# A change to a kernel

A Trainium2 kernel in raw Bass. Each change is traced through the code before it is run; then its result is given, and at the end why.

## The inputs

From the reference program:

~~~python
D_MODEL = 1024
BATCH = 1
SEQ = 256
DEPTH = 2
DEC_BATCH = 8
DEC_SEQ = 4
PAST_LEN = 1024
PAGE_SIZE = 128
N_A_LAYERS = DEPTH // 2
N_B_LAYERS = DEPTH - N_A_LAYERS
EPS = 1e-6
NEG = -1e30
CHUNK = 128
D_AV = 2 * D_MODEL
A_GROUPS = 8
A_GROUP_DIM = D_AV // A_GROUPS
HEAD_DIM = 64
WINDOWS = (128, 512, 2048)
DILATIONS = (1, 4, 16)
N_GROUPS_B = len(WINDOWS)
HPG = 4
N_HEADS_B = N_GROUPS_B * HPG
ATT_W = N_HEADS_B * HEAD_DIM
PEER_HEADS = 8
N_KEYS = 128
N_EXPERTS = N_KEYS * N_KEYS
D_QUERY = 256
D_HALF = D_QUERY // 2
PEER_TOPK = 16
PEER_BLOCK = 256
kernel_name = "yoco_gmlp_dilated_peer_step"
_drawn_inputs = setup_inputs
def setup_inputs(seed: int = 0) -> dict:
    key = jax.random.key(seed)
    ks = jax.random.split(key, 24)
    f32 = jnp.float32
    def nrm(k, shape, scale):
        return jax.random.normal(k, shape, f32) * scale
    def gain(k, shape):
        return 1.0 + 0.05 * jax.random.normal(k, shape, f32)
    lens = [min(w, PAST_LEN) for w in WINDOWS]
    return {
        'x_prompt': nrm(ks[0], (BATCH, SEQ, D_MODEL), 1.0),
        'x_sample': nrm(ks[1], (DEC_BATCH, DEC_SEQ, D_MODEL), 1.0),
        'cache_kv_w128': nrm(ks[2], (DEC_BATCH, lens[0], 2, HPG, HEAD_DIM), 1.0),
        'cache_kv_w512': nrm(ks[3], (DEC_BATCH, lens[1], 2, HPG, HEAD_DIM), 1.0),
        'cache_kv_w2048': nrm(ks[4], (DEC_BATCH, lens[2], 2, HPG, HEAD_DIM), 1.0),
        'a_norm': gain(ks[5], (N_A_LAYERS, D_MODEL)),
        'a_w_in': nrm(ks[6], (N_A_LAYERS, D_MODEL, 2 * D_AV), D_MODEL ** -0.5),
        'a_v_norm': gain(ks[7], (N_A_LAYERS, D_AV)),
        'a_w_s': nrm(ks[8], (N_A_LAYERS, A_GROUPS, CHUNK, CHUNK), 0.5 * CHUNK ** -0.5),
        'a_b_s': 1.0 + 0.1 * jax.random.normal(ks[9], (N_A_LAYERS, A_GROUPS, CHUNK), f32),
        'a_w_out': nrm(ks[10], (N_A_LAYERS, D_AV, D_MODEL), D_AV ** -0.5),
        'kv_norm': gain(ks[11], (D_MODEL,)),
        'w_kv': nrm(ks[12], (D_MODEL, 2 * ATT_W), D_MODEL ** -0.5),
        'b_norm': gain(ks[13], (N_B_LAYERS, D_MODEL)),
        'b_w_q': nrm(ks[14], (N_B_LAYERS, D_MODEL, ATT_W), D_MODEL ** -0.5),
        'b_w_o': nrm(ks[15], (N_B_LAYERS, ATT_W, D_MODEL), ATT_W ** -0.5),
        'ffn_norm': gain(ks[16], (DEPTH, D_MODEL)),
        'peer_w_q': nrm(ks[17], (DEPTH, D_MODEL, PEER_HEADS * D_QUERY), D_MODEL ** -0.5),
        'peer_sub_keys': nrm(ks[18], (DEPTH, 2, N_KEYS, D_HALF), D_HALF ** -0.5),
        'peer_u': nrm(ks[19], (DEPTH, N_EXPERTS, D_MODEL), D_MODEL ** -0.5),
        'peer_v': nrm(ks[20], (DEPTH, N_EXPERTS, D_MODEL), PEER_HEADS ** -0.5),
        'final_norm': gain(ks[21], (D_MODEL,)),
    }
def setup_inputs(seed=0):
    import zlib
    import numpy as np
    out = dict(_drawn_inputs(seed))
    spreads = {}
    factors = {'b_norm': 3.868}
    for name, (base, spread) in spreads.items():
        noise = np.random.default_rng([zlib.crc32(name.encode()), seed]).standard_normal(out[name].shape)
        drawn = base * np.exp(spread * noise) if base else spread * noise
        out[name] = __import__('jax').numpy.asarray(drawn.astype(out[name].dtype))
    for name, factor in factors.items():
        out[name] = (out[name] * factor).astype(out[name].dtype)
    return out
~~~

## The kernel

This version passes the check below. Parts that the changes do not touch are left out, as marked.

~~~python
from contextlib import ExitStack
import numpy as np
import concourse.bass as bass
from concourse import mybir
F32 = mybir.dt.float32
F16 = mybir.dt.float16
F32R = mybir.dt.float32r
U32 = mybir.dt.uint32
ACT = mybir.ActivationFunctionType
ALU = mybir.AluOpType
AXX = mybir.AxisListType.X
P = 128
D = 1024
DC = D // P
NPROMPT, NB, NS = 256, 8, 4
NSAMP = NB * NS
T = NPROMPT + NSAMP
TILES = [(0, 128), (128, 128), (256, 32)]
EPS = 1e-6
DAV = 2 * D
FC = DAV // P
AG = 8
HP = 16
PH = 8
SH = 2
TOP = 16
NK = 128
NQ = 4
EQ = NK // NQ
GT = 8
NGG = T // GT
NX = 4
GR = NGG // 2
WINDOWS_OF_GATES = [(0, 15), (3, 15), (0, 15), (0, 15)]
LEAD = 2
RH = 2
CREDIT = 3
GATE_PARTS = 2
GATE_SCALE = 2.0 ** 14
NG, HPG, HD = 3, 4, 64
WINDOWS = (128, 512, 2048)
DILS = (1, 4, 16)
NHB = NG * HPG
AW = NHB * HD
AC = AW // P
PAST = 1024
SLOPES = [float(np.float32(2.0 ** (-8.0 * (i + 1) / NHB))) for i in range(NHB)]
CK = [128, 128, 64]
CS = [1, 4, 4]
COFF = [0, 256, 1280]
KV = 2304
SCOLS = sum(CK) + NG * NSAMP
BLK = 2048
R = 4
HBLK = BLK // 2
HI_SLOTS, LO_SLOTS = 4, 2
HI_LEAD, LO_LEAD = 3, 2
SPLIT = 7 * EQ
CCHUNKS = [(0, 1), (1, 3), (3, 6), (6, 10), (10, 14), (14, 19), (19, 25), (25, 32)]
STAGES = [("up", 1, 0, None), ("down", 0, 1, (0, [0, 1, 2], {0: [3], 1: [4, 5], 2: [6], 3: [7]})),
# ... lines 61 to 63 left out
BIG = -3.0e38
TO_ACT = [("v", 12), ("u", FC), ("q0", HP), ("s0", 9), ("U0", NK),
          ("qb", AC), ("qn", 2), ("k", AC), ("vn", 9), ("sp", 2), ("pp", 20),
          ("q1", HP), ("s1", 9), ("U1", NK)]
TO_DVE = [("na", 1), ("gate", FC), ("wo", DC), ("n0", 1), ("e0", 3), ("V0", NQ * DC),
          ("nb", 1), ("qk", 48), ("sc", 3), ("ps", 24), ("ob", DC), ("n1", 1), ("e1", 3),
          ("V1", NQ * DC), ("nf", 1)]
def due(done, of, q):
    first, last = WINDOWS_OF_GATES[q]
    return min(GR, max(0, (16 * done - first * of) * GR // ((last - first) * of)))
def gated_after(q):
    out = {h: [] for h in range(EQ + 1)}
    for it in range(2):
        for s in range(128):
            for j in range(due(s, 128, q), due(s + 1, 128, q)):
                out[16 * it + s // 8 + 1].append(GR * it + j)
    return out
def share(k, of, n):
    return k * n // of
def starts(stages):
    at, out = 0, {}
    for name, n in stages:
        out[name] = at
        at += n
    return out
def build(nc, i, o):
    A0, D0 = starts(TO_ACT), starts(TO_DVE)
    with ExitStack() as ctx:
        def sem(name):
            return ctx.enter_context(nc.semaphore(name))
        cursor = {"at": (nc.sbuf_base + 31) // 32 * 32}
        def at_address(name, at, shape, dt=F32):
            return nc.alloc_sbuf_tensor_at(name, shape, dt, offset=at)
        def place(name, shape, dt=F32):
            at = cursor["at"]
            size = int(np.prod(shape[1:])) * (2 if dt == F16 else 4)
            cursor["at"] = at + (size + 31) // 32 * 32
            return at_address(name, at, shape, dt), at
        xT, _ = place("xT", [P, DC, T])
# ... lines 103 to 107 left out
        mid, mid_at = place("mid", [P, 3 * DAV])
# ... lines 109 to 116 left out
        stat, _ = place("stat", [P, 16])
        warm, _ = place("warm", [P, 8])
        halves, _ = place("halves", [P, 2, T], F16)
        parts, _ = place("parts", [P, GATE_PARTS, T], F16)
        iota_twice, _ = place("iota_twice", [P, NK, 2], F16)
        iota_top, _ = place("iota_top", [P, TOP])
        ident, _ = place("ident", [P, P])
        ident_r, _ = place("ident_r", [NSAMP, NSAMP], F32R)
        ones, _ = place("ones", [P, P])
        gains, _ = place("gains", [P, 6, DC])
        hots, hots_at = place("hots", [P, 1664])
        work = at_address("work", hots_at, [P, 5632])
        C_hi, shared_at = place("C_hi", [P, EQ, T], F32R)
        cursor["at"] = hots_at + 4 * 5632
        hT, _ = place("hT", [P, DC, T])
        rs, _ = place("rs", [P, 3, T])
        slots, slots_at = place("slots", [P, 3, T])
        q_lo = at_address("q_lo", slots_at, [NSAMP, AW], F32R)
        skT, _ = place("skT", [P, 2, 2, NK])
        sbias, _ = place("sbias", [P, SCOLS])
        q_hi, _ = place("q_hi", [NSAMP, AW], F32R)
        cursor["at"] = max(cursor["at"], shared_at + 4 * EQ * T)
        assert cursor["at"] <= nc.sbuf_usable_end
        ps = ctx.enter_context(nc.psum_tensor("ps", [P, 8, 512], F32))
        def view(t, at, *shape, parts=P):
            n = int(np.prod(shape))
            v = t[0:parts, at:at + n]
            if len(shape) == 1:
                return v
            names = "abcd"[:len(shape)]
            return v.rearrange(f"p ({' '.join(names)}) -> p {' '.join(names)}",
                               **{c: s for c, s in zip(names, shape)})
# ... lines 149 to 161 left out
        S = view(big, EQ * T, HP, NK)
# ... lines 163 to 178 left out
        C = view(big, 0, 2, EQ, T)
        aq = view(wide, 0, AC, T)
        ak = view(wide, AC * T, AC, T)
        Sk = view(wide, 2 * AC * T, NG, P)
        Ss = view(wide, 2 * AC * T + 384, SCOLS)
        av = view(mid, 0, 3, AW)
        dist = view(mid, 2304, NG, 2, 256)
        Pps = [view(mid, 3840, NG, 256), view(work, 0, NG, 256)]
        PpTs = [view(mid, 4608, 6, P), view(work, 768, 6, P)]
        PsT = view(mid, 5376, 6, P)
        Vc = view(big, 0, NB, KV)
        Kc = Vc
        prod = view(work, 0, 16, HD)
        hkv = view(work, 1536, DC, T)
        qn = slots[0:NSAMP].rearrange("p a b -> p (a b)")[:, 0:AW]
        landed = [sem(f"landed{r}") for r in range(R)]
# ... lines 195 to 197 left out
        act_full, act_free = sem("act_full"), sem("act_free")
        dve_full, dve_free = sem("dve_full"), sem("dve_free")
# ... lines 200 to 212 left out
        exp_in, exp_out = sem("exp_in"), sem("exp_out")
        slot_ready = sem("slot_ready")
        hot_ready = sem("hot_ready")
        gate_full, gate_free = sem("gate_full"), sem("gate_free")
        dstep = sem("dstep")
        q_parts = sem("q_parts")
        samples_full, samples_out = sem("samples_full"), sem("samples_out")
        vc_loaded, dist_loaded = sem("vc_loaded"), sem("dist_loaded")
        k_landed = [sem(f"k_landed{b}") for b in range(NB)]
        k_used = sem("k_used")
        sm_in, sm_exp, sm_out = sem("sm_in"), sem("sm_exp"), sem("sm_out")
        pp_in, pp_exp, pp_out = sem("pp_in"), sem("pp_exp"), sem("pp_out")
        moved = sem("moved")
# ... lines 226 to 259 left out
        def _(pool):
# ... lines 261 to 267 left out
            pool.dma_start(wsp, i["wsp"]).then_inc(mix_loaded, 16)
            pool.dma_start(wss[0:NSAMP], i["wss"]).then_inc(mix_loaded, 16)
            pool.dma_start(maskp, i["maskp"]).then_inc(mix_loaded, 16)
            pool.dma_start(masks[0:NSAMP], i["masks"]).then_inc(mix_loaded, 16)
            def early_lower_parts(e0):
                def ring_round(it):
                    for k in range(2 * R):
                        n = e0 + k
                        pool.wait_ge(ehi_made, n + 1 if it is None else it * (2 * R) + (n + 1))
                        if n >= LO_SLOTS or it is not None:
                            begun = n - LO_SLOTS + 2
                            pool.wait_ge(ehalves_begun, begun if it is None else it * (2 * R) + begun)
                        pool.tensor_tensor(ew_lo[:, k % LO_SLOTS, :], ring[:, k // 2, (k % 2) * HBLK:(k % 2 + 1) * HBLK],
                                           ew_hi[:, k % HI_SLOTS, :], ALU.subtract).then_inc(elo_made, 1)
# ... lines 282 to 291 left out
            def load_cache(dst, b, which, done):
                for g in range(NG):
                    n, s = CK[g], CS[g]
                    rows = cache[g][b].rearrange("(r s) k c -> r s k c", r=n)[:, 0:s, which, :]
                    d = dst[0:n, COFF[g]:COFF[g] + s * 256].rearrange("p (s c) -> p s c", s=s)
                    pool.dma_start(d, rows).then_inc(done, 16)
# ... lines 298 to 317 left out
        def _(pe):
            state = {"block": 0, "half": 0}
            def arrived(n, i4=None, rounds=0):
                want = 16 * (n // R + 1)
                pe.wait_ge(landed[n % R], want if i4 is None else i4 * (16 * rounds) + want)
                return n % R
            def act_bank(stage, k):
                if k < 4:
                    if A0[stage] > 0:
                        pe.wait_ge(act_free, A0[stage])
                else:
                    pe.wait_ge(act_free, A0[stage] + k - 3)
                return k % 4
            def dve_bank(stage, k):
                if k < 4:
                    if D0[stage] > 0:
                        pe.wait_ge(dve_free, D0[stage])
                else:
                    pe.wait_ge(dve_free, D0[stage] + k - 3)
                return 4 + k % 4
            def mean_square(stage, nth):
                b = dve_bank(stage, 0)
                for c in range(DC):
                    pe.wait_ge(squares, (nth - 1) * NX + c * NX // DC + 1)
                    last = pe.matmul(ps[:, b, 0:T], ones[:], hT[:, c, :], start=(c == 0), stop=(c == DC - 1))
                last.then_inc(dve_full, 1)
# ... lines 344 to 453 left out
                def gate_groups(q, done, of, it):
                    if q is None:
                        return
                    nth = layer * NQ + q
                    for j in range(due(done, of, q), due(done + 1, of, q)):
                        pe.wait_ge(hot_ready, it * GR + (nth * NGG + j + 1))
                        pe.wait_ge(gate_free, it * GR + (nth * NGG + j - 1 + CREDIT))
                        for t in range(GT):
                            for c in range(GATE_PARTS):
                                g = pe.matmul(ps[:, 6 + j % 2, t * EQ:(t + 1) * EQ], hot1[:, j % RH, t // 2, :, t % 2],
                                              hot2[:, j % RH, c, t // 2, :, t % 2], start=(c == 0), stop=(c == GATE_PARTS - 1))
                        g.then_inc(gate_full, 1)
# ... lines 466 to 482 left out
                def product(out, h, tile, hi, lo, start, stop):
                    at = slice(tile * P, (tile + 1) * P)
                    one = pe.matmul(out, w_hi[:, h % HI_SLOTS, at], hi, start=start, stop=False)
                    two = pe.matmul(out, w_hi[:, h % HI_SLOTS, at], lo, start=False, stop=False)
                    if tile == 0:
                        if h % 2 == 0:
                            one.then_inc(blocks_begun, 1)
                        two.then_inc(halves_begun, 1)
                    return pe.matmul(out, w_lo[:, h % (2 * R), at], hi, start=False, stop=stop)
# ... lines 492 to 548 left out
            def spread_queries(first, last_):
                for n in range(first, last_):
                    b_, g, pr = n // 6, n // 2 % 3, n % 2
                    b = dve_bank("qk", n)
                    for j in range(2):
                        tok = NS * b_ + 2 * pr + j
                        for k, part in enumerate((q_hi, q_lo)):
                            last = pe.matmul(ps[:, b, j * 256:(j + 1) * 256],
                                             ident_r[:, tok:tok + 1].broadcast_to((NSAMP, P)),
                                             part[:, g * 256:(g + 1) * 256], start=(k == 0), stop=(k == 1))
                    last.then_inc(dve_full, 1)
# ... lines 560 to 577 left out
            for fg in range(3):
# ... lines 579 to 589 left out
                state["block"] += 1
            pe.wait_ge(k_used, NB)
            b = dve_bank("sc", 0)
            at = 0
# ... lines 594 to 600 left out
                    for g in range(NG):
                        row = par * HD
                        last = pe.matmul(ps[32 * h:32 * h + 32, b, g * NSAMP:(g + 1) * NSAMP],
                                         aq[row:row + HD, 2 * g + h // 2, NPROMPT:T],
                                         ak[row:row + HD, 2 * g + h // 2, NPROMPT:T], start=True, stop=True)
                last.then_inc(dve_full, 1)
            def prompt_scores(u):
                h, m = u // 2, u % 2
                row = (h % 2) * HD
                for g in range(NG):
                    b = dve_bank("ps", 3 * u + g)
                    pe.matmul(ps[:, b, 0:P * (m + 1)], aq[row:row + HD, 2 * g + h // 2, m * P:(m + 1) * P],
                              ak[row:row + HD, 2 * g + h // 2, 0:P * (m + 1)],
                              start=True, stop=True).then_inc(dve_full, 1)
            prompt_scores(0)
            prompt_scores(1)
            pe.wait_ge(sm_out, 1)
            b = act_bank("sp", 0)
# ... lines 619 to 622 left out
            last.then_inc(act_full, 1)
            b = act_bank("sp", 1)
            for g in range(NG):
                last = pe.transpose(ps[0:NSAMP, b, g * P:(g + 1) * P], Ss[:, at:at + NSAMP], ident[:])
                at += NSAMP
            last.then_inc(act_full, 1)
            def sample_products():
                for g in range(NG):
                    for pr in range(2):
                        dst = ps[:, 3, (g * 2 + pr) * 64:(g * 2 + pr + 1) * 64]
                        dst3 = dst.rearrange("p (j t) -> p j t", j=2)
                        yield pe.matmul(dst, av[0:NSAMP, 2, g * 256 + pr * P:g * 256 + (pr + 1) * P],
                                        PsT[0:NSAMP, 3 + g, pr * 64:(pr + 1) * 64], start=True, stop=False,
                                        skip_group_check=True)
                        prob = PsT[0:CK[g], g, pr * 64:(pr + 1) * 64].rearrange("p (j t) -> p j t", j=2)
                        for b_ in range(NB):
                            for s in range(CS[g]):
                                w = NS // CS[g]
                                t0 = NS * b_ + s * w
                                at = COFF[g] + s * 256 + pr * P
                                yield pe.matmul(dst3[:, :, t0:t0 + w], Vc[0:CK[g], b_, at:at + P],
                                                prob[:, :, t0:t0 + w], start=False,
                                                stop=(b_ == NB - 1 and s == CS[g] - 1), skip_group_check=True)
            pe.wait_ge(act_free, A0["pp"])
            pe.wait_ge(vc_loaded, 16 * NG * NB)
            sample = sample_products()
            nsample = 2 * sum(1 + NB * s for s in CS)
            def sample_share(k):
                last = None
                for _ in range(share(k, 16, nsample), share(k + 1, 16, nsample)):
                    last = next(sample)
                return last
            def unit_bank(kk):
                if kk >= 3:
                    pe.wait_ge(act_free, A0["pp"] + kk - 2)
                return kk % 3
            kk = 0
            for u in range(8):
                h, m = u // 2, u % 2
                if u + 2 < 8:
                    prompt_scores(u + 2)
                sample_share(2 * u)
                pe.wait_ge(pp_out, u + 1)
                for half in range(m + 1):
                    b = unit_bank(kk)
                    kk += 1
                    for g in range(NG):
                        last = pe.transpose(ps[:, b, g * P:(g + 1) * P], Pps[m][:, g, half * P:(half + 1) * P], ident[:])
                    last.then_inc(act_full, 1)
                last = sample_share(2 * u + 1)
                if u == 7:
                    last.then_inc(samples_full, 1)
                pe.wait_ge(act_free, A0["pp"] + kk)
                b = unit_bank(kk)
                kk += 1
                row = (h % 2) * HD
                for g in range(NG):
                    f0 = g * 256 + h * HD
                    for half in range(m + 1):
                        last = pe.matmul(ps[row:row + HD, b, g * P:(g + 1) * P], av[:, half, f0:f0 + HD],
                                         PpTs[m][:, half * 3 + g, :], start=(half == 0), stop=(half == m))
                last.then_inc(act_full, 1)
            pe.wait_ge(act_free, A0["q1"])
            pe.wait_ge(samples_out, 1)
            for c in range(DC):
                b = dve_bank("ob", c)
# ... lines 689 to 704 left out
        def _(act):
            def full(stage, k):
                act.wait_ge(act_full, A0[stage] + k + 1)
                return k % 4
            def norm_part(nth):
                if nth > 1:
                    act.wait_ge(x_ready, nth - 1)
                for k in range(NX):
                    if nth == 1:
                        act.wait_ge(x_loaded[k], 16)
                    piece = slice(k * DC // NX, (k + 1) * DC // NX)
                    act.activation(hT[:, piece, :], xT[:, piece, :], ACT.Square).then_inc(squares, 1)
                act.activation(warm[:, nth - 1:nth], ones[:, 0:1], ACT.Sqrt)
                act.wait_ge(ms_ready, nth if nth == 1 else nth + 1)
                act.activation(rs[:, 1, :], rs[:, 0, :], ACT.Sqrt).then_inc(root_ready, 1)
            def early_upper(e0, k):
                bl = early_block[e0 // 16] + k // 2
                act.wait_ge(landed[bl % R], 16 * (bl // R + 1))
                if e0 + k >= HI_SLOTS:
                    act.wait_ge(ehalves_begun, e0 + k - HI_SLOTS + 2)
                act.activation(ew_hi[:, k % HI_SLOTS, :], ring[:, bl % R, (k % 2) * HBLK:(k % 2 + 1) * HBLK],
                               ACT.Copy).then_inc(ehi_made, 1)
            def early_outputs(stage, e0, dst, function, first=0, last=16):
                for c in range(first, last):
                    if c + HI_LEAD < 16:
                        early_upper(e0, c + HI_LEAD)
                    act.wait_ge(act_full, A0[stage] + c + 1)
                    act.activation(dst[:, c, :], ps[:, c % 4, 0:T], function).then_inc(act_free, 1)
            def early_h(chunks_before):
                for c in range(DC):
                    act.wait_ge(h_ready, chunks_before + c + 1)
                    act.activation(eh_hi[:, c, :], hT[:, c, :], ACT.Copy).then_inc(eh_hi_made, 1)
# ... lines 737 to 756 left out
            def peer(layer):
# ... lines 758 to 766 left out
                def upper_part(k, it=None, per=16):
                    n = layer * SPLIT + k
                    bl = block0 + k // 2
                    want = 16 * (bl // R + 1)
                    act.wait_ge(landed[bl % R], want if it is None else it * (2 * per) + want)
                    if n >= HI_SLOTS or it is not None:
                        begun = n - HI_SLOTS + 2
                        act.wait_ge(halves_begun, begun if it is None else it * per + begun)
                    act.activation(w_hi[:, k % HI_SLOTS, :], ring[:, bl % R, (k % 2) * HBLK:(k % 2 + 1) * HBLK],
                                   ACT.Copy).then_inc(hi_made, 1)
                def gates_applied(q):
                    act.wait_ge(gate_free, (layer * NQ + q + 1) * NGG + CREDIT)
                    if q:
                        act.wait_ge(dve_full, D0[f"V{layer}"] + q * DC)
                def upper_C(q, pieces):
                    for e0, e1 in pieces:
                        act.activation(C_hi[:, e0:e1, :], C[:, q % 2, e0:e1, :], ACT.Copy).then_inc(C_hi_made, 1)
# ... lines 784 to 786 left out
                    def step(h, it=None):
                        upper_part(k0 + h, it, 8)
                        act.wait_ge(act_full, u0 + h + 1 if it is None else it * 8 + (u0 + h + 1))
                        e = h if it is None else it * 8 + h
                        act.activation(C[:, q % 2, e, :], ps[:, h % 4, 0:T], ACT.Gelu_apprx_tanh).then_inc(act_free, 1)
# ... lines 792 to 819 left out
                for m in range(2):
                    for g4 in range(4):
                        b = full(f"s{layer}", 4 * m + g4)
                        act.activation(S2[:, m, g4 * 512:(g4 + 1) * 512], ps[:, b, :], ACT.Copy).then_inc(act_free, 1)
                b = full(f"s{layer}", 8)
                act.activation(Ssam.rearrange("p a b -> p (a b)"), ps[:, b, :], ACT.Copy).then_inc(act_free, 1)
                act.activation(h_hi[:], hT[:], ACT.Copy).then_inc(h_hi_made, 1)
                k0 = A0[f"U{layer}"]
                with act.Fori(0, EQ // 8) as it:
# ... lines 829 to 845 left out
            for c in range(AC):
                b = full("qb", c)
                act.activation(aq[:, c, :], ps[:, b, 0:T], ACT.Copy, scale=HD ** -0.5).then_inc(act_free, 1)
            act.activation(ident_r[:], ident[0:NSAMP, 0:NSAMP], ACT.Copy)
            for k in range(2):
                b = full("qn", k)
                act.activation(q_hi[:, k * 384:(k + 1) * 384], ps[0:NSAMP, b, 0:384], ACT.Copy)
                act.activation(qn[:, k * 384:(k + 1) * 384], ps[0:NSAMP, b, 0:384], ACT.Copy).then_inc(act_free, 1)
            for c in range(AC):
                b = full("k", c)
                act.activation(ak[:, c, :], ps[:, b, 0:T], ACT.Copy).then_inc(act_free, 1)
            for fg in range(3):
                for m, (t0, tn) in enumerate(TILES):
                    b = full("vn", 3 * fg + m)
                    act.activation(av[0:tn, m, fg * 256:(fg + 1) * 256], ps[0:tn, b, 0:256],
                                   ACT.Copy).then_inc(act_free, 1)
            act.wait_ge(sm_in, 1)
            act.activation(Ss, Ss, ACT.Exp, bias=stat[:, 9:10], accum_out=stat[:, 10:11]).then_inc(sm_exp, 1)
            def unit_exp(u):
                m = u % 2
                act.wait_ge(pp_in, u + 1)
                act.activation(Pps[m][:, :, 0:P * (m + 1)], Pps[m][:, :, 0:P * (m + 1)], ACT.Exp,
                               bias=stat[:, 11 + 2 * m:12 + 2 * m],
                               accum_out=stat[:, 12 + 2 * m:13 + 2 * m]).then_inc(pp_exp, 1)
            unit_exp(0)
            b = full("sp", 0)
            act.activation(PsT[:, 0:2, :].rearrange("p a b -> p (a b)"), ps[:, b, 0:256], ACT.Copy)
            act.activation(PsT[0:CK[2], 2, :], ps[0:CK[2], b, 256:384], ACT.Copy).then_inc(act_free, 1)
            b = full("sp", 1)
            act.activation(PsT[0:NSAMP, 3:6, :].rearrange("p a b -> p (a b)"), ps[0:NSAMP, b, 0:384],
                           ACT.Copy).then_inc(act_free, 1)
            kk = 0
            for u in range(8):
                h, m = u // 2, u % 2
                row = (h % 2) * HD
                if u + 1 < 8:
                    unit_exp(u + 1)
                for half in range(m + 1):
                    act.wait_ge(act_full, A0["pp"] + kk + 1)
                    act.activation(PpTs[m][:, 3 * half:3 * half + 3, :].rearrange("p a b -> p (a b)"),
                                   ps[:, kk % 3, 0:384], ACT.Copy).then_inc(act_free, 1)
                    kk += 1
                act.wait_ge(act_full, A0["pp"] + kk + 1)
                dst = hT[row:row + HD, :, m * P:(m + 1) * P]
                for g in range(NG):
                    last = act.activation(dst[:, 2 * g + h // 2, :], ps[row:row + HD, kk % 3, g * P:(g + 1) * P], ACT.Copy)
                last.then_inc(act_free, 1)
                kk += 1
            act.wait_ge(samples_full, 1)
            o3 = ps[:, 3, 0:384].rearrange("p (c j t) -> p c j t", c=AC, j=2)
            act.activation(hT[0:HD, 0:AC, NPROMPT:T], o3[0:HD, :, 0, :], ACT.Copy)
            act.activation(hT[HD:P, 0:AC, NPROMPT:T], o3[HD:P, :, 1, :], ACT.Copy).then_inc(samples_out, 1)
            peer(1)
            norm_part(5)
        @block.vector
        def _(dve):
            count = {"n": 0, "it": None, "per": 0}
            def step(ins):
                count["n"] += 1
                ins.then_inc(dstep, 1)
            def last_step():
                it = count["it"]
                dve.wait_ge(dstep, count["n"] if it is None else it * count["per"] + count["n"])
            def link(ins):
                step(ins)
                last_step()
            def loop(n, per, body):
                n0 = count["n"]
                with dve.Fori(0, n) as it:
                    count["it"], count["per"] = it, per
                    body(it)
                assert count["n"] == n0 + per, (count["n"] - n0, per)
                count["it"], count["n"] = None, n0 + n * per
            def full(stage, k):
                dve.wait_ge(dve_full, D0[stage] + k + 1)
                return 4 + k % 4
            def newton(r, ms, tmp):
                link(dve.tensor_tensor(tmp, r, r, ALU.mult))
                link(dve.tensor_tensor(tmp, tmp, ms, ALU.mult))
                link(dve.tensor_scalar(tmp, tmp, -0.5, 1.5, ALU.mult, ALU.add))
                link(dve.tensor_tensor(r, r, tmp, ALU.mult))
            def norm(stage, nth_root, gain, split=None):
                b = full(stage, 0)
                dve.tensor_scalar(rs[:, 0, :], ps[:, b, 0:T], 1.0 / D, EPS, ALU.mult, ALU.add).then_inc(dve_free, 1)
                dve.wait_ge(dve_free, D0[stage] + 1)
                dve.engine_nop().then_inc(ms_ready, 1)
                dve.wait_ge(root_ready, nth_root)
                link(dve.reciprocal(rs[:, 2, :], rs[:, 1, :]))
                newton(rs[:, 2, :], rs[:, 0, :], rs[:, 1, :])
                scaled(gain, split)
            def early_lower_h(before, c):
                dve.wait_ge(eh_hi_made, before + c + 1)
                dve.tensor_tensor(eh_lo[:, c, :], hT[:, c, :], eh_hi[:, c, :], ALU.subtract).then_inc(eh_lo_made, 1)
            def scaled(gain, split=None, out=hT):
                for c in range(DC):
                    if split is not None and c >= 2:
                        early_lower_h(split, c - 2)
                    dve.scalar_tensor_tensor(out=out[:, c, :], in0=xT[:, c, :], scalar=gains[:, gain, c:c + 1],
                                             in1=rs[:, 2, :], op0=ALU.mult, op1=ALU.mult).then_inc(h_ready, 1)
                if split is not None:
                    early_lower_h(split, DC - 2)
                    early_lower_h(split, DC - 1)
            def add_chunks(stage):
                for c in range(DC):
                    b = full(stage, c)
                    dve.tensor_tensor(xT[:, c, :], xT[:, c, :], ps[:, b, 0:T], ALU.add).then_inc(dve_free, 1)
                dve.wait_ge(dve_free, D0[stage] + DC)
                dve.engine_nop().then_inc(x_ready, 1)
            dve.memset(stat[:], 1.0).then_inc(moved, 1)
# ... lines 955 to 986 left out
            def peer(layer):
                norm(f"n{layer}", 3 + 2 * layer, 1 if layer == 0 else 4, split=(layer + 1) * DC)
                def take_wait():
                    dve.memset(stat[:, 15:16], 0.0)
# ... lines 991 to 1032 left out
                def route_prompt(m):
                    link(dve.tensor_copy(S.rearrange("p a b -> p (a b)").unsqueeze(1), S2[:, bass.ds(m, 1), :]))
                    route(m, S, PH)
# ... lines 1036 to 1052 left out
                def lower_part(n):
                    N = layer * SPLIT + n
                    dve.wait_ge(hi_made, N + 1)
                    dve.tensor_tensor(w_lo[:, n % (2 * R), :], ring[:, n // 2 % R, n % 2 * HBLK:(n % 2 + 1) * HBLK],
                                      w_hi[:, n % HI_SLOTS, :], ALU.subtract).then_inc(lo_made, 1)
# ... lines 1058 to 1089 left out
                def apply_gates(q, j):
                    dve.wait_ge(gate_full, (layer * NQ + q) * NGG + j + 1)
                    dst = C[:, q % 2, :, j * GT:(j + 1) * GT]
                    src = ps[:, 6 + j % 2, 0:GT * EQ].rearrange("p (t e) -> p e t", t=GT)
                    dve.scalar_tensor_tensor(out=dst, in0=src, scalar=1.0 / GATE_SCALE, in1=dst,
                                             op0=ALU.mult, op1=ALU.mult).then_inc(gate_free, 1)
                    if j + LEAD < NGG:
                        one_hot_group(q, j + LEAD)
                def lower_C(q, chunks):
                    for k in chunks:
                        e0, e1 = CCHUNKS[k]
                        dve.wait_ge(C_hi_made, (layer * NQ + q) * len(CCHUNKS) + k + 1)
                        dve.tensor_tensor(C_lo[:, q % 2, e0:e1, :], C[:, q % 2, e0:e1, :], C_hi[:, e0:e1, :],
                                          ALU.subtract).then_inc(C_lo_made, 1)
                def add_output(q, dc):
                    k = D0[f"V{layer}"] + q * DC + dc
                    dve.wait_ge(dve_full, k + 1)
                    dve.tensor_tensor(xT[:, dc, :], xT[:, dc, :], ps[:, 4 + dc % 2, 0:T], ALU.add).then_inc(dve_free, 1)
                for nth, (kind, q, gates, lows) in enumerate(STAGES):
                    if gates is not None:
                        for j in range(LEAD):
                            one_hot_group(gates, j)
                        dve.wait_ge(act_free, A0[f"U{layer}"] + (gates + 1) * EQ)
                        made = gated_after(gates)
                    if lows is not None:
# ... lines 1115 to 1126 left out
                    if gates is not None:
                        for j in made[EQ]:
                            apply_gates(gates, j)
                dve.wait_ge(dve_free, D0[f"V{layer}"] + NQ * DC)
                dve.engine_nop().then_inc(x_ready, 1)
            peer(0)
            norm("nb", 4, 3)
            scaled(2, out=hkv)
            dve.wait_ge(act_free, A0["k"])
            dve.tensor_tensor(q_lo[:], qn, q_hi[:], ALU.subtract).then_inc(q_parts, 1)
            for b_ in range(NB):
                dve.wait_ge(k_landed[b_], 16 * NG)
                for g in range(NG):
                    n = CK[g]
                    for pr in range(2):
                        b = full("qk", (b_ * NG + g) * 2 + pr)
                        if CS[g] == 1:
# ... lines 1144 to 1147 left out
                        dve.tensor_tensor(prod[0:n, 8 * pr:8 * pr + 8, :].rearrange("p (a h) e -> p a (h e)", a=2),
                                          keys, ps[0:n, b, :].rearrange("p (a b) -> p a b", a=2),
                                          ALU.mult).then_inc(dve_free, 1)
                    dve.wait_ge(dve_free, D0["qk"] + (b_ * NG + g) * 2 + 2)
                    out = Sk[0:n, g, :].rearrange("p (h t) -> p t h", h=HPG)[:, NS * b_:NS * b_ + NS, :]
                    last = dve.tensor_reduce(out, prod[0:n].rearrange("p (t h) e -> p t h e", h=HPG), AXX, ALU.add)
                    if g < NG - 1:
                        link(last)
                last.then_inc(k_used, 1)
                dve.wait_ge(k_used, b_ + 1)
            dve.wait_ge(sbias_loaded, 16)
            b = full("sc", 0)
            dve.tensor_tensor(Ss[:, 0:320], sbias[:, 0:320], ps[:, b, 0:320], ALU.add).then_inc(dve_free, 1)
            for par in range(2):
                b = full("sc", 1 + par)
                for h in (par, par + 2):
                    rows = slice(32 * h, 32 * h + 32)
                    last = dve.tensor_tensor(Ss[rows, 320:SCOLS], sbias[rows, 320:SCOLS], ps[rows, b, 0:96], ALU.add)
                last.then_inc(dve_free, 1)
            dve.wait_ge(dve_free, D0["ps"])
            link(dve.reduce_max(stat[:, 9:10], Ss, AXX))
            dve.tensor_scalar(stat[:, 9:10], stat[:, 9:10], -1.0, None, ALU.mult).then_inc(sm_in, 1)
            dve.wait_ge(sm_exp, 1)
            link(dve.reciprocal(stat[:, 10:11], stat[:, 10:11]))
            dve.tensor_scalar(Ss, Ss, stat[:, 10:11], None, ALU.mult).then_inc(sm_out, 1)
            dve.wait_ge(dist_loaded, 16)
            def unit_scores(u):
                h, m = u // 2, u % 2
                n = P * (m + 1)
                if u >= 2:
                    dve.wait_ge(act_free, A0["pp"] + sum(3 if w % 2 else 2 for w in range(u - 1)))
                for g in range(NG):
                    b = full("ps", 3 * u + g)
                    dve.scalar_tensor_tensor(out=Pps[m][:, g, 0:n], in0=dist[:, g, m, 0:n], scalar=SLOPES[g * HPG + h],
                                             in1=ps[:, b, 0:n], op0=ALU.mult, op1=ALU.add).then_inc(dve_free, 1)
                dve.wait_ge(dve_free, D0["ps"] + 3 * u + 3)
                top = stat[:, 11 + 2 * m:12 + 2 * m]
                link(dve.tensor_reduce(top, Pps[m][:, :, 0:n], mybir.AxisListType.XY, ALU.max))
                dve.tensor_scalar(top, top, -1.0, None, ALU.mult).then_inc(pp_in, 1)
            unit_scores(0)
            for u in range(8):
# ... lines 1189 to 1194 left out
                link(dve.reciprocal(total, total))
                dve.tensor_scalar(Pps[m][:, :, 0:n], Pps[m][:, :, 0:n], total, None, ALU.mult).then_inc(pp_out, 1)
            add_chunks("ob")
            peer(1)
            norm("nf", 6, 5)
def _lhs_blocks(w):
    m = w.shape[1] // 256
    return w.reshape(8, 128, m, 2, 128).transpose(2, 1, 3, 0, 4).reshape(m, 128, 2048)
def _constants():
    r = np.arange(128)
    out = {"ident": np.eye(128), "iota": np.tile(r, (128, 1)), "maskp": r[:, None] <= r[None, :]}
# ... lines 1206 to 1229 left out
def _layout(a):
# ... lines 1231 to 1241 left out
    i["wss"] = np.tile(ws[:, :4, :4].transpose(2, 0, 1), (8, 1, 8))
    i["bsp"] = a["a_b_s"][0]
    i["bss"] = np.tile(a["a_b_s"][0][:, :4], (1, 8))
# ... lines 1245 to 1258 left out
_OUTS = {"yT": (128, 8, 288), "a_v_prompt": (128, 2048), "a_v_sample": (32, 2048), "kT": (128, 6, 288),
         "v_prompt": (128, 2, 768), "v_sample": (32, 768)}
def kernel(**inputs):
# ... lines 1262 to 1265 left out
    ins = {k: nc.dram_tensor(f"in_{k}", v.shape, mybir.dt.from_np(v.dtype), kind="ExternalInput").ap()
           for k, v in laid.items()}
    outs = {k: nc.dram_tensor(f"out_{k}", s, F32, kind="ExternalOutput").ap() for k, s in _OUTS.items()}
# ... lines 1269 to 1280 left out
~~~

## The check

Each version is built for the chip and then run in the instruction-level simulator with its race detector on. The run must end, and the outputs must be finite and agree with the reference within bounds. A version can fail by a data race, a semaphore race, a deadlock, NaN or inf, wrong values, a read of memory that it has not written, or a refusal by the build. The simulator fills memory that was never written with NaN and refuses most reads of bytes that still belong to an earlier tile.

## Change 1, to the kernel above

~~~diff
--- before.py
+++ after.py
@@ -185,7 +185,10 @@
         dist = view(mid, 2304, NG, 2, 256)
         Pps = [view(mid, 3840, NG, 256), view(work, 0, NG, 256)]
         PpTs = [view(mid, 4608, 6, P), view(work, 768, 6, P)]
-        PsT = view(mid, 5376, 6, P)
+        PsM0 = view(work, 3840, NB, 4 * NS)
+        PsM = view(work, 3968, 2, NB, 64)
+        PsN = view(mid, 5376, NG, NB, 32)
+        sampled = view(work, 1536, 2 * NG, 256)
         Vc = view(big, 0, NB, KV)
         Kc = Vc
         prod = view(work, 0, 16, HD)
@@ -216,7 +219,9 @@
         gate_full, gate_free = sem("gate_full"), sem("gate_free")
         dstep = sem("dstep")
         q_parts = sem("q_parts")
-        samples_full, samples_out = sem("samples_full"), sem("samples_out")
+        samples_full, samples_moved = sem("samples_full"), sem("samples_moved")
+        samples_turned, samples_out = sem("samples_turned"), sem("samples_out")
+        masks_cleared = sem("masks_cleared")
         vc_loaded, dist_loaded = sem("vc_loaded"), sem("dist_loaded")
         k_landed = [sem(f"k_landed{b}") for b in range(NB)]
         k_used = sem("k_used")
@@ -604,12 +609,17 @@
                                          aq[row:row + HD, 2 * g + h // 2, NPROMPT:T],
                                          ak[row:row + HD, 2 * g + h // 2, NPROMPT:T], start=True, stop=True)
                 last.then_inc(dve_full, 1)
+            def prompt_place(u, g):
+                n = P * (u % 2 + 1)
+                bank, at = (4, g * P) if u % 2 == 0 else (5 + g // 2, g % 2 * 256)
+                return ps[:, bank, at:at + n]
             def prompt_scores(u):
                 h, m = u // 2, u % 2
                 row = (h % 2) * HD
                 for g in range(NG):
-                    b = dve_bank("ps", 3 * u + g)
-                    pe.matmul(ps[:, b, 0:P * (m + 1)], aq[row:row + HD, 2 * g + h // 2, m * P:(m + 1) * P],
+                    if g == 0:
+                        pe.wait_ge(dve_free, D0["ps"] + 3 * max(u - 1, 0))
+                    pe.matmul(prompt_place(u, g), aq[row:row + HD, 2 * g + h // 2, m * P:(m + 1) * P],
                               ak[row:row + HD, 2 * g + h // 2, 0:P * (m + 1)],
                               start=True, stop=True).then_inc(dve_full, 1)
             prompt_scores(0)
@@ -626,42 +636,43 @@
                 last = pe.transpose(ps[0:NSAMP, b, g * P:(g + 1) * P], Ss[:, at:at + NSAMP], ident[:])
                 at += NSAMP
             last.then_inc(act_full, 1)
+            def sample_place(half, g):
+                n = half * NG + g
+                return ps[:, (2, 3, 7)[n // 2], n % 2 * 256:n % 2 * 256 + 256]
             def sample_products():
-                for g in range(NG):
-                    for pr in range(2):
-                        dst = ps[:, 3, (g * 2 + pr) * 64:(g * 2 + pr + 1) * 64]
-                        dst3 = dst.rearrange("p (j t) -> p j t", j=2)
-                        yield pe.matmul(dst, av[0:NSAMP, 2, g * 256 + pr * P:g * 256 + (pr + 1) * P],
-                                        PsT[0:NSAMP, 3 + g, pr * 64:(pr + 1) * 64], start=True, stop=False,
-                                        skip_group_check=True)
-                        prob = PsT[0:CK[g], g, pr * 64:(pr + 1) * 64].rearrange("p (j t) -> p j t", j=2)
-                        for b_ in range(NB):
-                            for s in range(CS[g]):
-                                w = NS // CS[g]
-                                t0 = NS * b_ + s * w
-                                at = COFF[g] + s * 256 + pr * P
-                                yield pe.matmul(dst3[:, :, t0:t0 + w], Vc[0:CK[g], b_, at:at + P],
-                                                prob[:, :, t0:t0 + w], start=False,
-                                                stop=(b_ == NB - 1 and s == CS[g] - 1), skip_group_check=True)
+                for half in range(2):
+                    for g in range(NG):
+                        dst = sample_place(half, g)
+                        cols = slice(g * 256, (g + 1) * 256)
+                        yield pe.matmul(dst, PsN[0:NSAMP, g, 4 * half:4 * half + 4, :].rearrange("p b r -> p (b r)"),
+                                        av[0:NSAMP, 2, cols], start=True, stop=False, skip_group_check=True)
+                        for s in range(CS[g]):
+                            at = COFF[g] + s * 256
+                            for k in range(4):
+                                b_ = 4 * half + k
+                                prob = PsM0[:, b_, :] if g == 0 else PsM[0:CK[g], g - 1, b_, 15 * s:15 * s + 16]
+                                yield pe.matmul(dst[32 * k:32 * k + 16], prob, Vc[0:CK[g], b_, at:at + 256],
+                                                start=False, stop=(s == CS[g] - 1), skip_group_check=True)
             pe.wait_ge(act_free, A0["pp"])
             pe.wait_ge(vc_loaded, 16 * NG * NB)
             sample = sample_products()
-            nsample = 2 * sum(1 + NB * s for s in CS)
+            nsample = sum(2 + NB * s for s in CS)
             def sample_share(k):
                 last = None
-                for _ in range(share(k, 16, nsample), share(k + 1, 16, nsample)):
+                for _ in range(share(k, 12, nsample), share(k + 1, 12, nsample)):
                     last = next(sample)
                 return last
             def unit_bank(kk):
-                if kk >= 3:
-                    pe.wait_ge(act_free, A0["pp"] + kk - 2)
-                return kk % 3
+                if kk >= 2:
+                    pe.wait_ge(act_free, A0["pp"] + kk - 1)
+                return kk % 2
             kk = 0
             for u in range(8):
                 h, m = u // 2, u % 2
                 if u + 2 < 8:
                     prompt_scores(u + 2)
-                sample_share(2 * u)
+                if u < 6:
+                    sample_share(2 * u)
                 pe.wait_ge(pp_out, u + 1)
                 for half in range(m + 1):
                     b = unit_bank(kk)
@@ -669,9 +680,18 @@
                     for g in range(NG):
                         last = pe.transpose(ps[:, b, g * P:(g + 1) * P], Pps[m][:, g, half * P:(half + 1) * P], ident[:])
                     last.then_inc(act_full, 1)
-                last = sample_share(2 * u + 1)
-                if u == 7:
+                if u < 6:
+                    last = sample_share(2 * u + 1)
+                if u == 5:
                     last.then_inc(samples_full, 1)
+                if u == 6:
+                    pe.wait_ge(samples_moved, 1)
+                    for half in range(2):
+                        for g in range(NG):
+                            for pr in range(2):
+                                last = pe.transpose(sample_place(half, g)[:, pr * P:(pr + 1) * P],
+                                                    sampled[:, half * NG + g, pr * P:(pr + 1) * P], ident[:])
+                    last.then_inc(samples_turned, 1)
                 pe.wait_ge(act_free, A0["pp"] + kk)
                 b = unit_bank(kk)
                 kk += 1
@@ -869,11 +889,22 @@
                                accum_out=stat[:, 12 + 2 * m:13 + 2 * m]).then_inc(pp_exp, 1)
             unit_exp(0)
             b = full("sp", 0)
-            act.activation(PsT[:, 0:2, :].rearrange("p a b -> p (a b)"), ps[:, b, 0:256], ACT.Copy)
-            act.activation(PsT[0:CK[2], 2, :], ps[0:CK[2], b, 256:384], ACT.Copy).then_inc(act_free, 1)
+            act.wait_ge(masks_cleared, 2)
+            for g in range(NG):
+                n = CK[g]
+                turned = ps[0:n, b, g * P:(g + 1) * P].rearrange("p (h b t) -> p b t h", h=4, b=NB)
+                if g == 0:
+                    dst = PsM0.rearrange("p b (h t) -> p b t h", h=4)
+                else:
+                    dst = PsM[0:n, g - 1].rearrange("p b (s h t) -> p b s h t", s=NS, h=4)[:, :, :, :, 0]
+                last = act.activation(dst, turned, ACT.Copy)
+            last.then_inc(act_free, 1)
             b = full("sp", 1)
-            act.activation(PsT[0:NSAMP, 3:6, :].rearrange("p a b -> p (a b)"), ps[0:NSAMP, b, 0:384],
-                           ACT.Copy).then_inc(act_free, 1)
+            for g in range(NG):
+                last = act.activation(PsN[0:NSAMP, g, :, 0:16].rearrange("p b (h t) -> p b t h", h=4),
+                                      ps[0:NSAMP, b, g * P:(g + 1) * P].rearrange("p (h b t) -> p b t h", h=4, b=NB),
+                                      ACT.Copy)
+            last.then_inc(act_free, 1)
             kk = 0
             for u in range(8):
                 h, m = u // 2, u % 2
@@ -883,18 +914,33 @@
                 for half in range(m + 1):
                     act.wait_ge(act_full, A0["pp"] + kk + 1)
                     act.activation(PpTs[m][:, 3 * half:3 * half + 3, :].rearrange("p a b -> p (a b)"),
-                                   ps[:, kk % 3, 0:384], ACT.Copy).then_inc(act_free, 1)
+                                   ps[:, kk % 2, 0:384], ACT.Copy).then_inc(act_free, 1)
                     kk += 1
                 act.wait_ge(act_full, A0["pp"] + kk + 1)
                 dst = hT[row:row + HD, :, m * P:(m + 1) * P]
                 for g in range(NG):
-                    last = act.activation(dst[:, 2 * g + h // 2, :], ps[row:row + HD, kk % 3, g * P:(g + 1) * P], ACT.Copy)
+                    last = act.activation(dst[:, 2 * g + h // 2, :], ps[row:row + HD, kk % 2, g * P:(g + 1) * P], ACT.Copy)
                 last.then_inc(act_free, 1)
                 kk += 1
-            act.wait_ge(samples_full, 1)
-            o3 = ps[:, 3, 0:384].rearrange("p (c j t) -> p c j t", c=AC, j=2)
-            act.activation(hT[0:HD, 0:AC, NPROMPT:T], o3[0:HD, :, 0, :], ACT.Copy)
-            act.activation(hT[HD:P, 0:AC, NPROMPT:T], o3[HD:P, :, 1, :], ACT.Copy).then_inc(samples_out, 1)
+                if u == 5:
+                    act.wait_ge(samples_full, 1)
+                    for k, bank in enumerate((2, 3, 7)):
+                        last = act.activation(sampled[:, 2 * k:2 * k + 2, :].rearrange("p a b -> p (a b)"), ps[:, bank, :],
+                                              ACT.Copy)
+                    last.then_inc(samples_moved, 1)
+                if u == 6:
+                    act.wait_ge(samples_turned, 1)
+                    for n in range(2 * NG):
+                        half, g = n // NG, n % NG
+                        for pr in range(2):
+                            turned = ps[:, (2, 3, 7)[n // 2], n % 2 * 256 + pr * P:n % 2 * 256 + (pr + 1) * P].rearrange(
+                                "p (b r) -> p b r", b=4)
+                            for j in range(2):
+                                rows, at = slice(j * HD, (j + 1) * HD), NS * (2 * pr + j)
+                                last = act.activation(
+                                    hT[rows, 2 * g + pr, NPROMPT + 16 * half:NPROMPT + 16 * half + 16].rearrange(
+                                        "p (b t) -> p b t", b=4), turned[rows, :, at:at + NS], ACT.Copy)
+                    last.then_inc(samples_out, 1)
             peer(1)
             norm_part(5)
         @block.vector
@@ -1134,6 +1180,8 @@
             scaled(2, out=hkv)
             dve.wait_ge(act_free, A0["k"])
             dve.tensor_tensor(q_lo[:], qn, q_hi[:], ALU.subtract).then_inc(q_parts, 1)
+            dve.memset(work[:, 3968:3968 + 1024], 0.0).then_inc(masks_cleared, 1)
+            dve.memset(mid[0:NSAMP, 5376:5376 + 768], 0.0).then_inc(masks_cleared, 1)
             for b_ in range(NB):
                 dve.wait_ge(k_landed[b_], 16 * NG)
                 for g in range(NG):
@@ -1176,10 +1224,11 @@
                 n = P * (m + 1)
                 if u >= 2:
                     dve.wait_ge(act_free, A0["pp"] + sum(3 if w % 2 else 2 for w in range(u - 1)))
+                full("ps", 3 * u + 2)
                 for g in range(NG):
-                    b = full("ps", 3 * u + g)
+                    bank, at = (4, g * P) if m == 0 else (5 + g // 2, g % 2 * 256)
                     dve.scalar_tensor_tensor(out=Pps[m][:, g, 0:n], in0=dist[:, g, m, 0:n], scalar=SLOPES[g * HPG + h],
-                                             in1=ps[:, b, 0:n], op0=ALU.mult, op1=ALU.add).then_inc(dve_free, 1)
+                                             in1=ps[:, bank, at:at + n], op0=ALU.mult, op1=ALU.add).then_inc(dve_free, 1)
                 dve.wait_ge(dve_free, D0["ps"] + 3 * u + 3)
                 top = stat[:, 11 + 2 * m:12 + 2 * m]
                 link(dve.tensor_reduce(top, Pps[m][:, :, 0:n], mybir.AxisListType.XY, ALU.max))
~~~

### Trace

1. Hunks in order.
 - Views: `PsT` goes. `PsM0` is work 3840..3968, `PsM` work 3968..4992, `PsN` mid 5376..6144, `sampled` work 1536..3072.
 - Semaphores: `samples_moved`, `samples_turned` and `masks_cleared` are new.
 - PE scores: `prompt_place` puts even units in bank 4 and odd units in banks 5 and 6.
 - PE samples: probabilities become stationary, the outputs go to banks 2, 3 and 7, and there are 12 shares. `unit_bank` becomes modulo 2.
 - PE u=5 and u=6: a signal, then 12 transposes.
 - ACT: new mask writes, bank index modulo 2, a copy to `sampled` at u=5, copies to `hT` at u=6.
 - DVE: two memsets, and `unit_scores` reads the new places.

2. Do the new views fit? `work` has 5632 floats and `PsM` ends at 3968+2·8·64 = 4992. `mid` has 3·2048 = 6144 and `PsN` ends at 5376+3·8·32 = 6144. `Pps[1]` is 0..768, `PpTs[1]` is 768..1536, and `PpTs[0]` in mid ends at 5376. Only `hkv` (1536..3840) meets `sampled`. No bytes are added to the allocation.

3. Is `hkv` dead when ACT writes `sampled`? ACT has passed `full("vn", 8)` on act_full, so the K and V projections have finished. Those matmuls followed DVE's writes of `hkv`, so both the readers and the writer are ordered before ACT at u=5.

4. Can the memsets hit live data? `C_hi` starts at work 1664, so work 3968 lies inside it. DVE reached this point after `dve_free` for all of V0, whose sums need PE's last `C_hi` reads. For mid, the peer views and the output DMAs from mid are among the left-out lines. The printed lines show only that DVE is already past V0 and the `qn` stage. Nothing printed touches mid 5376 at that point. This stays the least visible point.

5. Are all stationary elements written? `PsM0` gets 128 partitions × 8 × 16 from the g=0 copy, so it needs no memset. `PsM` is zeroed by `work[:, 3968:3968 + 1024]`, then ACT writes element 16s+4h. `PsN` is zeroed on 32 partitions, then columns 0..15 of each b are written. ACT waits `masks_cleared` 2, and the two DVE memsets give exactly 2. PE waits `act_free` A0["pp"], which follows ACT's last copy, so the zeros are ordered too.

6. Does the window `15*s:15*s+16` select the right heads and tokens? The nonzero positions are 0, 4, ..., 60.
 - s=0 covers 0..15: 0, 4, 8, 12 give r = 4h.
 - s=1 covers 15..30: 16, 20, 24, 28 give r = 1, 5, 9, 13.
 - s=2 covers 30..45: 32..44 give r = 2, 6, 10, 14.
 - s=3 covers 45..60: 48..60 give r = 3, 7, 11, 15.

 So r = 4h+t with t=s, and each source is 16s+4h, written from token s and head h. The old product used `w = NS // CS[g]` = 1 with t0 = 4b+s, the same pairing. For g=0 the old w was 4, and `PsM0` holds every t.

7. Is the source order right? The `sc` stage writes partition 32h + token, so the transposed columns are (h b t). ACT reads `"p (h b t) -> p b t h"` with strides 4, 1 and 32. Source and destination both have three free dimensions 8, 4, 4.

8. Does accumulation hold? The first product per place has M = 4·32 = 128 and start=True, so it writes all 128 partitions and sets bits in all quadrants. The M=16 products then write `dst[32 * k:32 * k + 16]`, each in its own quadrant, with start=False, and add. Place n=1 shares bank 2 with n=0, and its start clears that bank's bits. The Trainium skill's PSUM page says this clears bits and not data. n=0 is complete by then, because the generator is sequential. Places 2, 3 and 4, 5 follow the same way. Rows 16..31 of each quadrant hold finite zeros, so the copy to `sampled` reads only written data. All these operands start at row 0, so no two distinct row tiles meet in one bank.

9. Counts: yields are 2·(5+17+17) = 78, and `nsample` = 10+34+34 = 78. Shares 0..11 run for u = 0..5. Share 0 takes 0..6, and share 11 takes 71..78, which is seven products, so `last` is not None when `samples_full` is attached.

10. Do the score banks clash? Unit 0 waits D0["ps"], by when all `sc` reads have ended. Unit 1 waits the same value and uses banks 5 and 6. Unit 2 waits +3, so unit 0 has been read. Unit 3 waits +6. Unit 7 waits +18, so units 0..5 are read. DVE calls `full("ps", 3 * u + 2)` before its first read, so PE never writes a bank while DVE reads it. Even units use 3·128 = 384 columns of bank 4. Odd units use 0..255 and 256..511 of bank 5, then 0..255 of bank 6. Row tiles 0 and 64 change only between units, with a `dve_free` wait between.

11. Two unit banks: kk=2 waits A0["pp"]+1, so item 0 is out. kk=19 waits +18, so items 0..17 are out, and bank 1's last user was item 17. ACT reads `kk % 2`, the same bank. The total is 4·2+4·3 = 20, equal to the stage's 20.

12. Could it deadlock? At PE u, scores u+2 need DVE to have scored unit u, which needs ACT to have drained units 0..u-2. PE issued those earlier. At u=5 PE signals `samples_full` before its last product, and ACT waits after reading that product. At u=6 PE waits `samples_moved`, which ACT gives before unit 6. ACT waits `samples_turned` after unit 6's product, and PE signals it before that product. DVE's loop is partly left out. No cycle appears.

13. Are banks 2, 3 and 7 free at both ends? They were last read in ACT or DVE stages covered by `act_free` A0["pp"] and `dve_free` D0["ps"]. The transposes overwrite them only after ACT's third copy signals `samples_moved`. The output stage waits `samples_out` before taking bank 7 at c=3, and q1 comes later on the same queue.

14. Does the final layout match? After the transpose, partition is j·64+e and column is 32k+4h+t. ACT takes `at` = 4·(2pr+j), so h = 2pr+j, and writes chunk 2g+pr at column 256+16·half+4k+t, which is token 4b+t. With j=1, source and destination both use partitions 64..127. V columns are g·256+h·64, so the head order agrees. In the last trip n=5 gives bank 7 at 256, half 1, g=2, matching `sample_place`.

15. Operands: the memsets write SBUF, ACT and DVE read PSUM as fp32, and offset 15·s is element-aligned. The matmuls have N=256 and their lhsT start partition is 0. `samples_full` and `samples_out` still reach only 1, for any left-out waiter.

16. Weighing: no certain fault was found. The riskiest new access is the overlapping-window read of `PsM`, closed by `act.wait_ge(masks_cleared, 2)` and the 16s+4h placement. The reuse of bank 7 is closed by `samples_moved` and `samples_out`. The remaining doubt is early clearing of bytes whose other users are left out. The forecast is that the version should pass.

Verdict before the run: it passes the check (chance of passing: 87 in 100).

### Result

The version passed the check. It also gave the right result on a Trainium2 chip.

## Why change 1 passed

A near version failed with a data race:

~~~text
PsumBankConflict: PSUM bank conflict (core 0): DVE READ(ps) and the earlier PE WRITE(ps) both use PSUM bank 4, partitions 0-31, and nothing orders them: the earlier instruction is PE instruction #9449 and engine DVE is only synchronized with PE instructions through #9448.
Prior Instruction I-8019 :  PE Matmult wait:S[dve_free]>=113 out=[dt.float32@ps_set+2304:[[4096, 128], [1, 128]]] in=[dt.float32@wide_52_set+2304:[[4608, 64], [1, 128]], dt.float32@wide_52_set+576:[[4608, 64], [1, 128]]] start_tensor_calc=True stop_tensor_calc=True tile_size=(64, 128) tile_position=(0, 0)  update:S[dve_full]++1
[cut]
~~~

From that version to this one (the hunks that bear on the fault; 4 others are left out):

~~~diff
--- before.py
+++ after.py
@@ -610,10 +610,15 @@
                                          ak[row:row + HD, 2 * g + h // 2, NPROMPT:T], start=True, stop=True)
                 last.then_inc(dve_full, 1)
+            def prompt_place(u, g):
+                n = P * (u % 2 + 1)
+                bank, at = (4, g * P) if u % 2 == 0 else (5 + g // 2, g % 2 * 256)
+                return ps[:, bank, at:at + n]
             def prompt_scores(u):
                 h, m = u // 2, u % 2
                 row = (h % 2) * HD
                 for g in range(NG):
-                    k = dve_bank("ps", 3 * u + g) - 4
-                    pe.matmul(ps[:, 4 + k // 2, k % 2 * 256:k % 2 * 256 + P * (m + 1)], aq[row:row + HD, 2 * g + h // 2, m * P:(m + 1) * P],
+                    if g == 0:
+                        pe.wait_ge(dve_free, D0["ps"] + 3 * max(u - 1, 0))
+                    pe.matmul(prompt_place(u, g), aq[row:row + HD, 2 * g + h // 2, m * P:(m + 1) * P],
                               ak[row:row + HD, 2 * g + h // 2, 0:P * (m + 1)],
                               start=True, stop=True).then_inc(dve_full, 1)
@@ -1220,8 +1225,9 @@
                 if u >= 2:
                     dve.wait_ge(act_free, A0["pp"] + sum(3 if w % 2 else 2 for w in range(u - 1)))
+                full("ps", 3 * u + 2)
                 for g in range(NG):
-                    k = full("ps", 3 * u + g) - 4
+                    bank, at = (4, g * P) if m == 0 else (5 + g // 2, g % 2 * 256)
                     dve.scalar_tensor_tensor(out=Pps[m][:, g, 0:n], in0=dist[:, g, m, 0:n], scalar=SLOPES[g * HPG + h],
-                                             in1=ps[:, 4 + k // 2, k % 2 * 256:k % 2 * 256 + n], op0=ALU.mult, op1=ALU.add).then_inc(dve_free, 1)
+                                             in1=ps[:, bank, at:at + n], op0=ALU.mult, op1=ALU.add).then_inc(dve_free, 1)
                 dve.wait_ge(dve_free, D0["ps"] + 3 * u + 3)
                 top = stat[:, 11 + 2 * m:12 + 2 * m]
~~~

Packing three score products into fewer banks is the easiest place to break. An even unit puts `g * P` for g = 0, 1, 2 in bank 4, so DVE must not read place 0 while PE writes place 1. `full("ps", 3 * u + 2)` prevents that by waiting for all three products before the first read. In the other direction, `pe.wait_ge(dve_free, D0["ps"] + 3 * max(u - 1, 0))` holds unit u until units 0..u-2 have been read. Alternate units use bank 4 or banks 5 and 6.

The near version waited per product with `full("ps", 3 * u + g) - 4` and used bank `4 + k // 2`, so k = 0 and k = 1 shared bank 4. Its message names a PE write at element 2304 = 4·512 + 256, width 128, with `dve_free` >= 113. D0["ps"] is 113, so this is unit 0, g = 1. DVE is ordered only through #9448, likely the g = 0 product, and its read is likely of that place.

The deciding rule is the message's: two engines on one bank and the same partitions need an order, even at different columns. The Trainium skill's PSUM page agrees and reports a hardware error for such pairs. The near version on a chip is not run.

The trace in hindsight. The forecast was right. Step 10 decided it: it pairs the whole-unit `full` wait with the unit-wide PE wait; its +3, +6 and +18 recount correctly.

Step 2 is false: "Only `hkv` (1536..3840) meets `sampled`". `C_hi` starts at work 1664 and `hots` ends there, so both also meet 1536..3072.

Step 15 is too broad: "their lhsT start partition is 0" with "N=256". The changed score products start at row 64 for odd h and have N=128 in even units; the words hold only for the sample products.

Step 16 ranks the `PsM` window first, while the near run points to the score banks.

Step 4 rested on left-out lines about earlier users of mid; the pass found no race there. Step 12's partly unseen DVE loop did not deadlock.

To carry over. When several matmul outputs are packed into one PSUM bank, check that the reader waits for the last write to that bank and not only for its own columns, and that the next write waits for the bank's last read.
